# A change to a kernel

A Trainium2 kernel in raw Bass. Each change is traced through the code before it is run; then its result is given, and at the end why.

## The inputs

From the reference program:

~~~python
D_MODEL = 1024
BATCH = 1
SEQ = 256
DEPTH = 2
HEAD_DIM = 64
EPS = 1e-6
N_BRANCH = 3
CONV_WIDTH = D_MODEL
CONV_KERNEL = 31
RET_HEADS = 4
RET_QK_DIM = D_MODEL // RET_HEADS
RET_V_DIM = 2 * RET_QK_DIM
RET_CHUNK = 128
RET_THETA = 10000.0
ATTN_HEADS = D_MODEL // HEAD_DIM
ATTN_KV_HEADS = 4
ATTN_WINDOW = 128
ATTN_BLOCK = 128
ROPE_THETA = 500000.0
ROPE_DIM = HEAD_DIM // 4
IN_SPLITS = (
    2 * CONV_WIDTH,
    CONV_WIDTH,
    RET_HEADS * RET_QK_DIM,
    RET_HEADS * RET_QK_DIM,
    RET_HEADS * RET_V_DIM,
    RET_HEADS * RET_V_DIM,
    ATTN_HEADS * HEAD_DIM,
    ATTN_KV_HEADS * HEAD_DIM,
    ATTN_KV_HEADS * HEAD_DIM,
    ATTN_HEADS * HEAD_DIM,
    N_BRANCH * D_MODEL,
)
IN_WIDTH = sum(IN_SPLITS)
D_MIX = D_MODEL
N_Q_HEADS = 8
N_KV_HEADS = 2
GQA_GROUP = N_Q_HEADS // N_KV_HEADS
D_ATTN = N_Q_HEADS * HEAD_DIM
D_KV = N_KV_HEADS * HEAD_DIM
WINDOW = 128
ATT_BLOCK = 128
N_BUCKETS = 32
MAX_DISTANCE = 128
D_CONV = D_MIX // 4
CONV_WIDTH_2 = 3
def setup_inputs(seed=0):
    out = dict(first_inputs(seed))
    for name, value in second_inputs(seed + 1).items():
        if name != "x":
            out[name + "_2"] = value
    return out
def setup_inputs(seed=0):
    import zlib
    import numpy as np
    out = dict(_drawn_inputs(seed))
    spreads = {}
    factors = {'conv_b': 4.766,
     'conv_ln_g': 7.603,
     'conv_ln_b': 8.0,
     'q_norm_g': 8.0,
     'k_norm_g': 8.0,
     'attn_sink': 8.0,
     'norm1_g_2': 6.029,
     'norm2_g_2': 8.0,
     'q_norm_g_2': 8.0,
     'k_norm_g_2': 8.0,
     'attn_sink_2': 22.073,
     'sgu_b_2': 8.0,
     'out_norm_g_2': 6.944}
    for name, (base, spread) in spreads.items():
        noise = np.random.default_rng([zlib.crc32(name.encode()), seed]).standard_normal(out[name].shape)
        drawn = base * np.exp(spread * noise) if base else spread * noise
        out[name] = __import__('jax').numpy.asarray(drawn.astype(out[name].dtype))
    for name, factor in factors.items():
        out[name] = (out[name] * factor).astype(out[name].dtype)
    return out
~~~

## The kernel

This version passes the check below. Parts that the changes do not touch are left out, as marked.

~~~python
import numpy as np
from contextlib import ExitStack
import concourse.bass as bass
from concourse import mybir
F32 = mybir.dt.float32
F32R = mybir.dt.float32r
U32 = mybir.dt.uint32
ACT = mybir.ActivationFunctionType
ALU = mybir.AluOpType
AX = mybir.AxisListType
P = 128
DEPTH = 2
D = 1024
KT = D // P
T = 256
# ... lines 16 to 59 left out
        elif pair in (1, 4):
            wide("rq", RQ, pair // 3)
        elif pair in (2, 5):
# ... lines 63 to 130 left out
class Steps:
    def __init__(self, engine, sem):
        self.engine, self.sem, self.n = engine, sem, 0
# ... lines 134 to 137 left out
    def wait(self, n=None):
        self.engine.wait_ge(self.sem, self.n if n is None else n)
# ... lines 140 to 177 left out
def first_layer(nc, env, l, inp):
# ... lines 179 to 186 left out
    pb = arena(nc, env["base"], tag)
    n0, n1 = COFF["cosr"][0], COFF["iota"][0]
    CO, PA = env["const1"], env["par1"]
    pb.at[0] = env["base1"]
# ... lines 191 to 203 left out
    pb = arena(nc, env["ring_end"], tag)
# ... lines 205 to 234 left out
    with ExitStack() as cx:
        psA = cx.enter_context(nc.psum_tensor("f_psA" + tag, [P, 4, CH], F32))
# ... lines 237 to 242 left out
        S = {n: cx.enter_context(nc.semaphore("f_" + n + tag)) for n in names}
# ... lines 244 to 264 left out
        with nc.Block() as block:
            @block.sync
            def _(sp):
                for u in range(NRAW, U1 + NRAW):
                    if u == ADA_FROM - 4:
                        sp.wait_ge(G["c_out"], 16)
                        sp.dma_start(c_row[:, :], inp["c_row"]).then_inc(S["in_crow"], 16)
                    a = ada_tile(u + 1)
                    if a is not None:
# ... lines 274 to 277 left out
                        else:
                            sp.wait_ge(S["ada_done"], a - 1)
                        sp.dma_start(ada[a % 2], inp["ada"][l * HALF_MOD + a, :, :]).then_inc(S["in_ada"], 16)
                    if u == U1:
                        sp.wait_ge(S["ada_done"], HALF_MOD)
# ... lines 283 to 291 left out
                if l == 0:
                    sp.wait_ge(S["x_done"], 4)
# ... lines 294 to 468 left out
            def _(act):
                converted = env["heads"]
                def heads(upto):
                    while converted[0] <= g0 + min(upto, U1 + 1):
# ... lines 473 to 476 left out
                        nc.scalar.activation(w_hi[:, g % NW, :], raw[:, g % NRAW, :], ACT.Copy).then_inc(G["hi_ready"], 1)
# ... lines 478 to 483 left out
                def cast_heads(first, dst, banks):
                    for b in range(banks):
                        act.wait_ge(S["small_ready"], first + b + 1)
                        nc.scalar.activation(dst[:, 2 * b:2 * b + 2, :], psS[:, (first + b) % 4, :].rearrange("p (a n) -> p a n", a=2),
                                             ACT.Copy, scale=0.5).then_inc(S["act_hi"], 1)
                heads(0)
                act.wait_ge(G["in_pa"], 16 * (l + 1))
                for kt in range(KT):
                    act.wait_ge(S["small_ready"], small["norm"] + kt // 2 + 1)
                    nc.scalar.activation(h_hi[:, kt, :], psS[:, (small["norm"] + kt // 2) % 4, (kt % 2) * T:(kt % 2 + 1) * T],
                                         ACT.Copy, scale=par["norm_g"][:, kt:kt + 1]).then_inc(S["h_hi_ready"], 1)
                nc.scalar.activation(par["decay"], par["decay"], ACT.Exp).then_inc(S["decay_exp"], 1)
                asq = 0
                for s in steps:
# ... lines 498 to 524 left out
                    elif name == "out0":
                        act.wait_ge(S["m_sum"], j + 1)
                        act.wait_ge(G["unit_done"], done("g0", 3))
                        nc.scalar.activation(h_hi[:, 2 * j:2 * j + 2, :], mf[:, 2 * j:2 * j + 2, :], ACT.Copy, scale=0.5).then_inc(S["m_hi"], 1)
                    elif name == "final":
                        for t in range(NT):
                            act.wait_ge(S["x_done"], 2 * j + t + 1)
# ... lines 532 to 542 left out
                    elif name == "conv_gate":
                        act.wait_ge(S["conv_p"], 1)
                        act.wait_ge(G["unit_done"], done("out1b", 1))
                        nc.scalar.activation(a_hi[:, :, :], cy[:, :, :], ACT.Copy, scale=0.25).then_inc(S["act_hi"], 1)
                    elif name in ("tq", "tk"):
                        m = small[f"tq{j}" if name == "tq" else "tk"]
                        dst = qT if name == "tq" else kT
                        for b in range(2):
# ... lines 551 to 553 left out
                            nc.scalar.activation(dst[:, k:k + 2, :].rearrange("p a n -> p (a n)"), psS[:, (m + b) % 4, :], ACT.Copy).then_inc(S["small_read"], 1)
                    elif name == "rv":
                        act.wait_ge(G["unit_done"], g0 + s["u"] + s["nu"])
                        for t in range(NT):
                            act.wait_ge(S["acc_read"], n + t)
                            nc.scalar.activation(rv[:, j % 2, t, :], psA[:, (n + t) % 4, :], ACT.Copy).then_inc(S["acc_read"], 1)
# ... lines 560 to 573 left out
                    elif name == "attn_probs":
# ... lines 575 to 579 left out
                        for hh in range(2):
                            nc.scalar.activation(pt[:, hh, :], psS[:, 2 + hh, :], ACT.Copy).then_inc(S["pt_read"], 1)
# ... lines 582 to 615 left out
            def _(dve):
# ... lines 617 to 619 left out
                def modulation(u):
                    a = ada_tile(u)
                    if a is not None:
                        if a == 0:
                            dve.wait_ge(S["in_crow"], 16)
                        dve.wait_ge(S["in_ada"], 16 * (a + 1))
                        V.scalar_tensor_tensor(ada[a % 2], ada[a % 2], 1.0, c_row[:, :], ALU.mult, ALU.mult, accum_out=mod[:, l * HALF_MOD + a:l * HALF_MOD + a + 1]).then_inc(S["ada_done"], 1)
# ... lines 627 to 701 left out
                for s in steps:
# ... lines 703 to 712 left out
                    A = [psA[:, (n + t) % 4, :] for t in range(NT)]
                    if name == "glu_a":
                        dve.wait_ge(S["tanh_ready"], tanh_at[n - 1] + 1)
                        for f in range(2):
                            V.scalar_tensor_tensor(vpad[:, 2 * j + f, PADC:PADC + T], tmp[:, tanh_at[n - 1] % 4, f * T:(f + 1) * T], 1.0,
                                                   A[0][:, f * T:(f + 1) * T], ALU.add, ALU.mult).then_inc(S["acc_read"], 1)
                    elif name == "cgate":
                        dve.wait_ge(S["tanh_ready"], tanh_at[n] + 1)
                        V.scalar_tensor_tensor(cg[:, 2 * j:2 * j + 2, :].rearrange("p a n -> p (a n)"), tmp[:, tanh_at[n] % 4, :], 1.0,
                                               A[0], ALU.add, ALU.mult).then_inc(S["acc_read"], 1)
# ... lines 723 to 729 left out
                    elif name in ("aq", "akv"):
# ... lines 731 to 737 left out
                        for t in range(NT):
# ... lines 739 to 748 left out
                            V.tensor_tensor(x, A[t][:, 0:nh * 64].rearrange("p (h n) -> p h n", n=64), r, ALU.mult).then_inc(S["acc_read"], 1)
# ... lines 750 to 768 left out
                    elif name in ("out0", "out1a", "out1b", "out2"):
# ... lines 770 to 775 left out
                        if name == "out2":
                            V.scalar_tensor_tensor(m, g, 1.0, A[0], ALU.add, ALU.mult).then_inc(S["acc_read"], 1)
                        else:
                            w = part[:, j % 2, :]
                            V.scalar_tensor_tensor(w, g, 1.0, A[0], ALU.add, ALU.mult).then_inc(S["acc_read"], 1)
# ... lines 781 to 887 left out
                    elif name == "final":
                        dve.wait_ge(G["in_x"], 16 * (l + 2))
                        for t in range(NT):
# ... lines 891 to 895 left out
                            V.tensor_tensor(x, A[t], x, ALU.add).then_inc(S["x_done"], 1)
# ... lines 897 to 903 left out
def clear_sems(nc, S):
    nums = sorted(s.num for s in S.values())
    first = 0
    for i in range(1, len(nums) + 1):
        if i == len(nums) or nums[i] != nums[i - 1] + 1:
            nc.gpsimd.sem_clear(range(nums[first], nums[i - 1] + 1))
            first = i
def persistent(nc, env, cx, inp):
    pb = arena(nc, (nc.sbuf_base + 31) // 32 * 32)
# ... lines 913 to 976 left out
NE = 128
# ... lines 978 to 1032 left out
MODS = 48
# ... lines 1034 to 1036 left out
    pb = arena(nc, env["base1"])
# ... lines 1038 to 1050 left out
        S = {n: cx.enter_context(nc.semaphore("p_" + n)) for n in names}
# ... lines 1052 to 1100 left out
def second_mixer(nc, env, l, inp):
# ... lines 1102 to 1110 left out
    pb = arena(nc, env["base"], tag)
# ... lines 1112 to 1118 left out
    pb = arena(nc, env["peer_at"], tag)
# ... lines 1120 to 1132 left out
    pb = arena(nc, env["par2_at"] + 896, tag)
# ... lines 1134 to 1149 left out
    with ExitStack() as cx:
        psA = cx.enter_context(nc.psum_tensor("s_psA" + str(l), [P, 4, CH], F32))
# ... lines 1152 to 1157 left out
        S = {n: cx.enter_context(nc.semaphore("s_" + n + str(l))) for n in names}
# ... lines 1159 to 1165 left out
        with nc.Block() as block:
            @block.sync
            def _(sp):
# ... lines 1169 to 1178 left out
                for i in range(RING):
                    sp.dma_start(q_raw[:, i, :], inp["down"][l * ND + i, :, :]).then_inc(Q["raw" + str(i)], 16)
                sp.wait_ge(S["x_done"], 4)
                sp.dma_start(x_dram, Xr[:, :, :]).then_inc(G["x_out"], 16)
            @block.tensor
            def _(pe):
# ... lines 1185 to 1198 left out
                for s in steps:
# ... lines 1200 to 1202 left out
                    if kind in "BC":
# ... lines 1204 to 1206 left out
                        for f in range(2):
                            for kt in range(KT):
                                c = kt * 256
                                if kind == "B":
# ... lines 1211 to 1217 left out
                    elif kind == "A":
# ... lines 1219 to 1238 left out
                    elif kind == "H":
                        u, first = s["u"], name == "outb"
                        if first:
# ... lines 1242 to 1247 left out
                        for t in range(NT):
                            for k in range(4):
                                kt = 4 * first + k
                                for i, (x, w) in enumerate(fp32_pieces(a_hi, a_lo, wh, wl)):
                                    last = nc.tensor.matmul(psA[:, (n_out[j] + t) % 4, :], x[:, kt, t * P:(t + 1) * P], w[:, k * CH:(k + 1) * CH],
                                                            start=first and k == 0 and i == 0, stop=not first and k == 3 and i == 2)
                            if not first and j == 1 and t == 0:
# ... lines 1255 to 1321 left out
            def _(act):
                converted = env["heads"]
                def heads(upto):
                    while converted[0] <= g0 + min(upto, U2 - 1):
# ... lines 1326 to 1328 left out
                        nc.scalar.activation(w_hi[:, g % NW, :], raw[:, g % NRAW, :], ACT.Copy).then_inc(G["hi_ready"], 1)
# ... lines 1330 to 1336 left out
                for name, j in ACT2:
# ... lines 1338 to 1350 left out
                    elif name == "g1":
                        for b in range(2):
                            act.wait_ge(S["g1_ready"], b + 1)
                            nc.scalar.activation(g1[:, b * CH:(b + 1) * CH], psS[:, 2 + b, :], ACT.Copy).then_inc(S["g1_read"], 1)
# ... lines 1355 to 1366 left out
                    elif name == "probs":
# ... lines 1368 to 1370 left out
                        for hh in range(2):
                            nc.scalar.activation(pt[:, hh, :], psS[:, 2 + hh, 0:384], ACT.Copy).then_inc(S["pt_read"], 1)
# ... lines 1373 to 1382 left out
                    elif name == "conv_hi":
                        act.wait_ge(S["c_n"], 1)
                        for k in range(2):
                            nc.scalar.activation(a_hi[:, 4 + k, :], cy[:, k, :], ACT.Copy, scale=par["gain"][:, 4 + k:5 + k]).then_inc(S["a_hi_ready"], 1)
# ... lines 1387 to 1390 left out
                    elif name == "sgu_t":
                        act.wait_ge(S["small_ready"], small["ts"] + 1)
                        for kk in range(2):
                            nc.scalar.activation(a_hi[:, 6 + kk, :], psS[:, small["ts"] % 4, kk * T:(kk + 1) * T], ACT.Copy,
                                                 scale=par["gain"][:, 6 + kk:7 + kk]).then_inc(S["a_hi_ready"], 1)
                    elif name == "attn_t":
                        for i in range(2):
                            act.wait_ge(S["small_ready"], small["ta"] + i + 1)
                            for kk in range(2):
                                kt = 2 * i + kk
                                nc.scalar.activation(a_hi[:, kt, :], psS[:, (small["ta"] + i) % 4, kk * T:(kk + 1) * T], ACT.Copy,
                                                     scale=par["gain"][:, kt:kt + 1]).then_inc(S["a_hi_ready"], 1)
                    elif name == "out":
                        for t in range(NT):
                            act.wait_ge(S["x_done"], 2 * j + t + 1)
                            nc.scalar.activation(sq[:, 2 * j + t, :], Xr[:, t, j * CH:(j + 1) * CH], ACT.Square, scale=1.0 / 32,
                                                 accum_out=xss[:, 2 * j + t:2 * j + t + 1]).then_inc(G["x_sq"], 1)
                            if j == 1:
                                for i in ((1, 2), (0,))[t == 0]:
                                    act.wait_ge(Q["raw" + str(i)], 16)
                                    nc.scalar.activation(q_hi[:, i, :], q_raw[:, i, :], ACT.Copy).then_inc(Q["hi_ready"], 1)
# ... lines 1412 to 1434 left out
            def _(dve):
# ... lines 1436 to 1472 left out
                for name, j in DVE2:
# ... lines 1474 to 1482 left out
                    A = [psA[:, ((n_out[j] if name == "out" else n) + t) % 4, :] for t in range(NT)]
                    if name in ("q", "kvsu"):
# ... lines 1485 to 1491 left out
                        for t in range(NT):
# ... lines 1493 to 1496 left out
                            else:
                                kx = kd[:, t, :].rearrange("p (h c n) -> p h c n", c=2, n=64)
                                x = kx[:, :, 0, :]
                                own.step(V.tensor_copy(av[:, t, :], A[t][:, P:2 * P]))
                                own.step(V.tensor_copy(su[:, t, :], A[t][:, 256:512]))
                            dve.wait_ge(S["a_rstd"], i + 1)
                            r = ARS[:, at[i]:at[i] + nh].rearrange("p (h n) -> p h n", n=1).to_broadcast([P, nh, 64])
                            V.tensor_tensor(x, A[t][:, 0:nh * 64].rearrange("p (h n) -> p h n", n=64), r, ALU.mult).then_inc(S["acc_read"], 1)
# ... lines 1505 to 1511 left out
                    elif name == "sv":
                        x = A[0].rearrange("p (g n) -> p g n", n=64)
# ... lines 1514 to 1518 left out
                    elif name == "ch":
                        V.tensor_copy(ch[:, :, :].rearrange("p a n -> p (a n)"), A[0]).then_inc(S["acc_read"], 1)
# ... lines 1521 to 1523 left out
                    elif name == "cc":
                        dve.wait_ge(S["const_ready"], 2)
                        V.tensor_tensor(zp[:, :, 2:T + 2], A[0].rearrange("p (a n) -> p a n", a=2), ch[:, :, :], ALU.mult).then_inc(S["acc_read"], 1)
# ... lines 1527 to 1540 left out
                    elif name == "cb":
                        y = cy[:, :, :].rearrange("p a n -> p (a n)")
                        V.tensor_tensor(y, A[0], y, ALU.mult).then_inc(S["acc_read"], 1)
# ... lines 1544 to 1616 left out
                    elif name == "out":
                        for t in range(NT):
# ... lines 1619 to 1622 left out
                            V.tensor_tensor(w, A[t], g1[:, c], ALU.mult).then_inc(S["acc_read"], 1)
                            dve.wait_ge(S["acc_read"], n_out[j] + t + 1)
                            V.tensor_tensor(Xr[:, t, c], Xr[:, t, c], w, ALU.add).then_inc(S["x_done"], 1)
                first_rest(0)
                first_tile(nc, dve, env, diag[:, 0, :], S["tile_diag"])
                for i in range(1, RING):
                    first_rest(i)
        clear(nc, S)
# ... lines 1631 to 1651 stand in the diff
    norm_no = env["norm_no"] = env["norm_no"] + 1
    tag = str(l)
    more = l < DEPTH - 1
    Xr, ident, xss, RS, mod, GS2 = env["X"], env["ident"], env["xss"], env["rstd"], env["mods"][l], env["gain2"]
    SH2 = mod[:, 24:32]
# ... lines 1657 to 1663 stand in the diff
    hot_at = pb.at[0]
    hot1 = pb("e_hot1", [P, HOTS, GROUP, NE])
    hot2 = pb("e_hot2", [P, HOTS, GROUP, NE])
# ... lines 1667 to 1669 left out
    A = pb("e_a", [P, NE, T])
# ... lines 1671 to 1673 left out
    after = arena(nc, B_at + NT * D * 4, tag)
    c_row = after("e_crow", [P, D])
    ada = [after("e_ada0", [P, D]), after("e_ada1", [P, D])]
    gact = after("e_gact", [P, 2, T])
# ... lines 1678 to 1685 left out
    late = arena(nc, A_at + FIRST * T * 4, str(l))
    keys = late("e_keys", [P, 16, NE])
    qp = late("e_qp", [P, 2, 2, T])
    sc = late("e_sc", [P, 8, 4, NE])
    sc2 = late("e_sc2", [P, 4, NE])
# ... lines 1691 to 1702 left out
    assert late.at[0] <= A_at + NE * T * 4
    with ExitStack() as cx:
        psN = env["psN"]
# ... lines 1706 to 1712 stand in the diff
        psS = lambda i: ps[:, i % 2, :]
        psW = lambda g: ps[:, g % 4, :].rearrange("p (k n) -> p n k", k=GROUP)
        psY = lambda t, c: ps[:, 2 * t + c, :]
        def lo_wait(engine, i):
            if i < RING:
                engine.wait_ge(Q["lo_first"], i + 1)
            elif i < BY_POOL:
                engine.wait_ge(S["lo_pool"], i + 1 - RING)
            else:
                engine.wait_ge(S["lo_dve"], i + 1 - BY_POOL)
        with nc.Block() as block:
            @block.sync
            def _(sp):
                n1 = COFF["iota"][0]
                def load(i):
                    if i < ND:
                        src = inp["down"][l * ND + i, :, :]
                    else:
                        src = inp["up"][l * NE + (i - ND), :, :]
                    lo_wait(sp, i - RING)
                    sp.dma_start(raw[:, i % RING, :], src).then_inc(raw_in[i % RING], 16)
                sp.dma_start(keys[:, :, :].rearrange("p g t -> p (g t)"), inp["keys"][l, :, :]).then_inc(S["in_keys"], 16)
# ... lines 1735 to 1741 stand in the diff
                        sp.dma_start(Xr[:, :, :], x_dram).then_inc(G["in_x"], 16)
                    a = next_mod(i) if more else None
                    if a is not None:
                        if a >= 2:
                            sp.wait_ge(S["ada_done"], a - 1)
                        sp.dma_start(ada[a % 2][:, :], inp["ada"][MODS + a, :, :]).then_inc(S["in_ada"], 16)
                    load(i)
                    if more and i in NEXT_LOADS:
                        k = NEXT_LOADS.index(i)
                        if k == 0:
                            sp.wait_ge(S["g_lo_ready"], FREE)
                            sp.dma_start(env["par2"], inp["par2"][l + 1, :, :]).then_inc(G["in_pa"], 16)
                        env["load"](sp, DEPTH * U1 + U2 + k)
                if not more:
                    for n in range(4):
                        t, c = divmod(n, 2)
                        sp.wait_ge(S["x_done"], n + 1)
                        sp.dma_start(x_dram[:, t, c * CH:(c + 1) * CH], Xr[:, t, c * CH:(c + 1) * CH]).then_inc(S["out_x"], 16)
                    sp.wait_ge(S["out_x"], 64)
            @block.gpsimd
            def _(pool):
                for i in range(RING, BY_POOL):
                    pool.wait_ge(Q["hi_ready"], i + 1)
                    nc.gpsimd.tensor_tensor(lo[:, i % RING, :], raw[:, i % RING, :], hi[:, i % RING, :].bitcast(F32),
# ... lines 1766 to 1769 left out
            def _(pe):
                def down(n):
                    lo_wait(pe, n)
                    if n >= 4:
                        pe.wait_ge(S["psd_read"], n - 3)
                    r = n % RING
                    for kt in range(KT):
                        c = slice(kt * P, (kt + 1) * P)
                        if n == 0:
                            pe.wait_ge(S["h_lo_ready"], kt + 1)
                        for i, (w, h) in enumerate(fp32_pieces(hi[:, r, c], lo[:, r, c], h_hi[:, kt, :], h_lo[:, kt, :])):
                            last = nc.tensor.matmul(psD(n), w, h, start=kt == 0 and i == 0, stop=kt == KT - 1 and i == 2)
                    last.then_inc(S["unit_done"], 1)
                def scores(h):
                    pe.wait_ge(S["psd_read"], 2 * h + 2)
                    if h >= 2:
                        pe.wait_ge(S["sc_copied"], h - 1)
                    for t in range(NT):
                        for k in range(2):
                            last = nc.tensor.matmul(psS(h)[:, (2 * t + k) * NE:(2 * t + k + 1) * NE], qp[:, h % 2, k, t * P:(t + 1) * P],
                                                    keys[:, 2 * h + k, :], start=True, stop=True)
                    last.then_inc(S["score_mm"], 1)
                def gates(g):
                    pe.wait_ge(S["hot1_ready"], g + 1)
                    pe.wait_ge(S["hot2_ready"], g + 1)
# ... lines 1795 to 1800 stand in the diff
                    last.then_inc(S["w_mm"], 1)
                def up(x):
                    lo_wait(pe, ND + x)
                    pe.wait_ge(S["g_lo_ready"], x + 1)
                    b, r = x % 2, (ND + x) % RING
                    for t in range(NT):
                        tok = slice(t * P, (t + 1) * P)
                        for i, g, w in ((0, g_hi, hi), (1, g_hi, lo), (2, g_lo, hi)):
                            for c in range(2):
                                last = nc.tensor.matmul(psY(t, c), g[:, b, tok], w[:, r, c * CH:(c + 1) * CH],
                                                        start=x == 0 and i == 0, stop=x == NE - 1 and i == 2)
                        if x == NE - 1 and t == 0:
# ... lines 1813 to 1818 left out
                down(0)
                down(1)
                pe.wait_ge(S["in_keys"], 16)
                for h in range(1, 8):
                    down(2 * h)
                    down(2 * h + 1)
# ... lines 1825 to 1831 stand in the diff
                for i in range(3):
# ... lines 1833 to 1844 stand in the diff
                    last = nc.tensor.matmul(psN[:, c // 4, (c % 4) * P:(c % 4 + 1) * P], mod[:, 40 + c:41 + c].to_broadcast([P, P]), ident[:, :],
# ... lines 1846 to 1851 stand in the diff
                    pe.wait_ge(S["tile_diag"], 1)
                    for b in range(4):
                        transpose_tile(nc, env, 0, b, diag[:, 0, :])
            @block.scalar
            def _(act):
                def head(i):
                    act.wait_ge(raw_in[i % RING], 16 * (i // RING + 1))
                    if i >= RING:
                        act.wait_ge(S["unit_done"], i - RING + 1)
                    nc.scalar.activation(hi[:, i % RING, :], raw[:, i % RING, :], ACT.Copy).then_inc(Q["hi_ready"], 1)
                def take(n):
                    act.wait_ge(S["unit_done"], n + 1)
                    x = n - PQ
                    if x < 0:
                        h, k = divmod(n, 2)
                        if h >= 2 and k == 0:
                            act.wait_ge(S["score_mm"], h - 1)
# ... lines 1869 to 1882 stand in the diff
                    act.wait_ge(S["score_mm"], h + 1)
                    nc.scalar.activation(sc[:, h, :, :].rearrange("p a n -> p (a n)"), psS(h), ACT.Copy).then_inc(S["sc_copied"], 1)
                def gated_last(g):
                    k = GROUP - 1
                    t = g * GROUP + k
                    if g >= HOTS:
                        act.wait_ge(S["w_mm"], g - HOTS + 1)
                    row = hot1[:, g % HOTS, k, :]
                    nc.scalar.activation(row, iota[:, :], ACT.Abs, bias=i1T[:, t:t + 1], scale=-1.0).then_inc(S["dist_ready"], 1)
# ... lines 1892 to 1908 stand in the diff
                    nc.scalar.activation(hv[:, kt, :], psN[:, kt // 2, (kt % 2) * T:(kt % 2 + 1) * T], ACT.Identity,
                                         scale=GS2[:, kt:kt + 1], bias=SH2[:, kt:kt + 1]).then_inc(S["hv_ready"], 1)
                for n in range(PQ + FIRST):
                    if n == PQ + FIRST - 4:
                        act.wait_ge(S["t_sub"], 1)
                        nc.scalar.activation(iv[:, 2, :, :], iv[:, 2, :, :], ACT.Exp).then_inc(S["t_exp"], 1)
                    take(n)
                    if 3 <= n <= PQ and (n % 2 or n == PQ):
                        scores_out(n // 2 - 1)
                    head(n + RING)
                act.wait_ge(S["picks_copied"], 3)
                nc.scalar.activation(ngT[:, :], gT[:, :].rearrange("p (g k) -> p g k", k=GROUP)[:, :, GROUP - 1], ACT.Copy, scale=-1.0).then_inc(S["neg_ready"], 1)
                act.wait_ge(S["neg_ready"], 1)
                gated_last(0)
                gated_last(1)
                for g in range(GROUPS):
# ... lines 1925 to 1938 stand in the diff
                        weighted_head(0)
                weighted_head(1)
                for x in range(NE):
                    if x + 2 < NE:
                        weighted_head(x + 2)
                    if x + RING < NE:
                        head(ND + x + RING)
                    if more and x in (NE - 10, NE - 8):
                        g = env["heads"][0]
                        act.wait_ge(env["raw_in"][g % env["NRAW"]], 16 * (g // env["NRAW"] + 1))
                        nc.scalar.activation(env["w_hi"][:, g % env["NW"], :], env["raw"][:, g % env["NRAW"], :], ACT.Copy).then_inc(G["hi_ready"], 1)
                        env["heads"][0] += 1
                    if x == FREE + 4:
                        act.wait_ge(S["gate_mm"], 1)
                        act.wait_ge(S["g_lo_ready"], FREE)
                        nc.scalar.activation(gate[:, :].rearrange("p (a n) -> p a n", a=2), psN[:, 0:2, :], ACT.Copy).then_inc(S["gate_ready"], 1)
                if more:
                    for n in range(4):
                        t, c = divmod(n, 2)
                        act.wait_ge(S["x_done"], n + 1)
# ... lines 1959 to 1961 left out
            def _(dve):
# ... lines 1963 to 1965 left out
                def choose(h):
# ... lines 1967 to 1979 left out
                    for t in range(NT):
                        first = tv[:, 0, t, h, :].rearrange("p (a c) -> p a c", c=1).to_broadcast([P, 16, 16])
                        second = tv[:, 1, t, h, :].rearrange("p (a c) -> p a c", a=1).to_broadcast([P, 16, 16])
                        own.step(V.tensor_tensor(cand[:, t, :].rearrange("p (a c) -> p a c", a=16), first, second, ALU.add))
# ... lines 1984 to 2012 left out
                def gated(g):
                    if g >= HOTS:
                        dve.wait_ge(S["w_mm"], g - HOTS + 1)
                    for k in range(GROUP - 1):
                        t = g * GROUP + k
                        ins = V.tensor_scalar(hot1[:, g % HOTS, k, :], iota[:, :], i1T[:, t:t + 1], gT[:, t:t + 1], ALU.is_equal, ALU.mult)
                    ins.then_inc(S["hot1_ready"], 1)
                    tokens = slice(g * GROUP, (g + 1) * GROUP)
                    V.tensor_tensor(hot2[:, g % HOTS, :, :], iota[:, :].rearrange("p (a n) -> p a n", a=1).to_broadcast([P, GROUP, NE]),
# ... lines 2022 to 2030 stand in the diff
                        V.tensor_tensor(lo[:, i % RING, :], raw[:, i % RING, :], hi[:, i % RING, :].bitcast(F32), ALU.subtract).then_inc(S["lo_dve"], 1)
                def modulation(i):
                    a = next_mod(i) if more else None
                    if a is not None:
                        if a == 0:
                            dve.wait_ge(S["in_crow"], 16)
                        dve.wait_ge(S["in_ada"], 16 * (a + 1))
                        V.scalar_tensor_tensor(ada[a % 2][:, :], ada[a % 2][:, :], 1.0, c_row[:, :], ALU.mult, ALU.mult,
                                               accum_out=env["mods"][l + 1][:, a:a + 1]).then_inc(S["ada_done"], 1)
# ... lines 2040 to 2046 stand in the diff
                dve.wait_ge(G["x_rstd"], NT * norm_no)
                V.tensor_scalar(diag[:, 1, :], ident[:, :], RS[:, 1:2], None, ALU.mult).then_inc(S["diag_ready"], 1)
                for kt in range(KT):
# ... lines 2050 to 2061 left out
                own.link(V.tensor_reduce(esum[:, :], e, AX.X, ALU.add))
                own.link(V.reciprocal(esum[:, :], esum[:, :]))
                V.tensor_tensor(e, e, esum[:, :].rearrange("p (a c) -> p a c", c=1).to_broadcast([P, 16, 16]), ALU.mult).then_inc(S["iv_ready"], 1)
                for i, dst in enumerate((i1T, i2T, gT)):
# ... lines 2066 to 2091 stand in the diff
                    if n == ND - 1:
                        weighted_rest(0)
                weighted_rest(1)
                for x in range(NE):
                    if x + 2 < NE:
                        weighted_rest(x + 2)
                    rest(ND + x + RING)
                    modulation(ND + x + 3)
# ... lines 2100 to 2106 left out
                dve.wait_ge(S["gate_ready"], 1)
                dve.wait_ge(S["half_done"], 1)
                dve.wait_ge(G["in_x"], 16 * (DEPTH + 2 + l))
                for n in range(5):
                    if n == 2:
                        dve.wait_ge(S["unit_done"], NU)
                    if n < 4:
                        t, c = divmod(n, 2)
                        cols = slice(c * CH, (c + 1) * CH)
                        V.tensor_tensor(prod[:, t, cols], psY(t, c), gate[:, cols], ALU.mult).then_inc(S["prod_done"], 1)
                    if n:
                        t, c = divmod(n - 1, 2)
                        cols = slice(c * CH, (c + 1) * CH)
                        dve.wait_ge(S["prod_done"], n)
                        V.tensor_tensor(Xr[:, t, cols], Xr[:, t, cols], prod[:, t, cols], ALU.add).then_inc(S["x_done"], 1)
# ... lines 2122 to 2125 left out
def program(nc, inp):
    env = dict(xd=inp["out"], bias_rows=inp["bias_rows"])
    with ExitStack() as cx:
# ... lines 2129 to 2132 left out
        for l in range(DEPTH):
            with ExitStack() as layer:
                names = "raw0 raw1 raw2 hi_ready lo_first".split()
# ... lines 2136 to 2139 left out
def unit_array(w, r0, c0, layout):
    tiles, cols = (4, 512) if layout == "A" else (8, 256)
# ... lines 2142 to 2181 left out
def second_arrays(c_2, rel_bias_2, w_ada_2, b_ada_2, norm1_g_2, norm2_g_2, w_in_2, q_norm_g_2, k_norm_g_2, attn_sink_2,
# ... lines 2183 to 2187 left out
    ada = np.empty((DEPTH * MODS, P, D), f)
    par = np.empty((DEPTH, P, P2N), f)
    for l in range(DEPTH):
        for u, (w, r0, c0, layout) in enumerate(SRC2):
            ws2[l * U2 + u] = unit_array(weights[w][l], r0, c0, layout)
        ada[l * MODS:(l + 1) * MODS] = w_ada_2[l].T.reshape(MODS, P, D)
# ... lines 2194 to 2207 left out
    return dict(c=np.tile(c_2[0], (P, 1)),
                rel=rel_bias_2, pick=pick, ada=ada, par2=par,
                sgw=np.ascontiguousarray(sgu_w_2.transpose(0, 3, 1, 2).reshape(DEPTH, P, 4 * P)),
                keys=np.ascontiguousarray(peer_sub_keys_2.transpose(0, 4, 1, 2, 3).reshape(DEPTH, P, 16 * NE)),
                down=np.concatenate([peer_wq_2.reshape(DEPTH, KT, P, PQ, P).transpose(0, 3, 2, 1, 4).reshape(DEPTH, PQ, P, D),
                                     peer_down_2.reshape(DEPTH, NE, NE, KT, P).transpose(0, 1, 4, 3, 2).reshape(DEPTH, NE, P, D)],
                                    axis=1).reshape(DEPTH * ND, P, D),
                up=peer_up_2.reshape(DEPTH * NE, NE, D)), ws2
# ... lines 2216 to 2237 left out
~~~

## The check

Each version is built for the chip and then run in the instruction-level simulator with its race detector on. The run must end, and the outputs must be finite and agree with the reference within bounds. A version can fail by a data race, a semaphore race, a deadlock, NaN or inf, wrong values, a read of memory that it has not written, or a refusal by the build. The simulator fills memory that was never written with NaN and refuses most reads of bytes that still belong to an earlier tile.

## Change 1, to the kernel above

~~~diff
--- before.py
+++ after.py
@@ -1631,21 +1631,24 @@
 PQ = 16
 ND = PQ + NE
 NU = ND + NE
-FIRST = 56
-STAGED = 11
+FIRST = 45
+SLOTS = 11
 GROUP = 4
 GROUPS = T // GROUP
 HOTS = 3
 RING = 3
 BY_POOL = PQ + FIRST + RING
-def staged_after(g):
-    n = (g + 1) * STAGED // GROUPS
-    return PQ + FIRST + n - 1 if n > g * STAGED // GROUPS else None
-ADA_UNIT = PQ + FIRST + STAGED + 8
+INSIDE = GROUPS
+def gelu_tiles(g):
+    return FIRST + max(0, g - 1)
+def gates_before(j):
+    return min(T, GROUP * (j + 2))
+ADA_UNIT = PQ + FIRST + INSIDE + 5
+ADA_SPAN = PQ + 2 * NE - 4 - ADA_UNIT
 def next_mod(i):
     k = i - ADA_UNIT
-    a = k * MODS // 176
-    return a if 0 <= a < MODS and (k == 0 or (k - 1) * MODS // 176 < a) else None
+    a = k * MODS // ADA_SPAN
+    return a if 0 <= a < MODS and (k == 0 or (k - 1) * MODS // ADA_SPAN < a) else None
 NEXT_LOADS = [ND + 84 + 9 * k for k in range(4)]
 def peer(nc, env, l, inp):
     x_dram, G, Q = env["xd"], env["G"], env["Q"]
@@ -1657,7 +1660,7 @@
     h_hi, h_lo = env["h_hi"], env["h_lo"]
     pb = arena(nc, env["X_at"], tag)
     B_at = pb.at[0]
-    B = pb("e_b", [P, STAGED, T])
+    B = pb("e_b", [P, SLOTS, T])
     i1T, i2T, gT = (pb("e_" + n, [P, T]) for n in ("i1T", "i2T", "gT"))
     ngT = pb("e_ngT", [P, GROUPS])
     iota = pb("e_iota", [P, P])
@@ -1706,7 +1709,7 @@
         ps = cx.enter_context(nc.psum_tensor("e_ps" + str(l), [P, 4, CH], F32))
         names = """in_const in_keys diag_ready half_done tile_diag hv_ready h_lo_ready norm_mm lo_pool lo_dve unit_done psd_read score_mm sc_copied
             dve_step t_sub t_exp iv_ready picks_mm picks_copied hot1_ready hot2_ready hot1_act dist_ready neg_ready w_mm w_read_dve w_read_act
-            staged_mult weighted g_hi_ready g_lo_ready gate_mm gate_ready prod_done x_done out_x in_crow in_ada ada_done""".split()
+            weighted g_hi_ready g_lo_ready gate_mm gate_ready prod_done x_done out_x in_crow in_ada ada_done""".split()
         S = {n: cx.enter_context(nc.semaphore("e_" + n + str(l))) for n in names}
         raw_in = [Q["raw0"], Q["raw1"], Q["raw2"]]
         psD = lambda n: psN[:, n % 4, 0:T]
@@ -1735,7 +1738,7 @@
                 sp.dma_start(iota[:, :], inp["consts"][:, n1:n1 + P]).then_inc(S["in_const"], 16)
                 for i in range(RING, NU):
                     if i == ADA_UNIT:
-                        sp.wait_ge(S["staged_mult"], 1)
+                        sp.wait_ge(S["weighted"], INSIDE)
                         if more:
                             sp.dma_start(c_row[:, :], inp["c_row"]).then_inc(S["in_crow"], 16)
                     if i == ADA_UNIT + 4:
@@ -1795,6 +1798,7 @@
                     pe.wait_ge(S["hot1_act"], g + 1)
                     if g >= 4:
                         pe.wait_ge(S["w_read_act"], g - 3)
+                        pe.wait_ge(S["w_read_dve"], g - 3)
                     for k in range(GROUP):
                         last = nc.tensor.matmul(ps[:, g % 4, k * NE:(k + 1) * NE], hot2[:, g % HOTS, k, :], hot1[:, g % HOTS, k, :],
                                                 start=True, stop=True)
@@ -1825,7 +1829,7 @@
                     scores(h - 1)
                 down(PQ)
                 scores(7)
-                for n in range(PQ + 1, PQ + FIRST):
+                for n in range(PQ + 1, PQ + FIRST - 1):
                     down(n)
                 pe.wait_ge(S["sc_copied"], 8)
                 pe.wait_ge(S["iv_ready"], 1)
@@ -1833,12 +1837,11 @@
                     for t in range(NT):
                         last = nc.tensor.transpose(ps[:, i, t * P:(t + 1) * P], iv[:, i, t, :], ident[:, :])
                     last.then_inc(S["picks_mm"], 1)
+                down(PQ + FIRST - 1)
                 for g in range(GROUPS):
                     gates(g)
-                    n = staged_after(g)
-                    if n is not None:
-                        down(n)
-                for n in range(PQ + FIRST + STAGED, ND):
+                    down(PQ + FIRST + g)
+                for n in range(PQ + FIRST + INSIDE, ND):
                     down(n)
                 pe.wait_ge(S["psd_read"], ND)
                 for c in range(KT):
@@ -1846,6 +1849,7 @@
                                             start=True, stop=True)
                 last.then_inc(S["gate_mm"], 1)
                 pe.wait_ge(S["w_read_act"], GROUPS)
+                pe.wait_ge(S["w_read_dve"], GROUPS)
                 for x in range(NE):
                     up(x)
                 if more:
@@ -1869,14 +1873,20 @@
                         ins = nc.scalar.activation(qp[:, h % 2, k, :], psD(n), ACT.Copy)
                     elif x < FIRST:
                         ins = nc.scalar.activation(A[:, x, :], psD(n), ACT.Gelu)
-                    elif x < FIRST + STAGED:
-                        if x == FIRST:
+                    elif x < FIRST + INSIDE:
+                        j = x - FIRST
+                        ready = gates_before(j)
+                        if j == 0:
                             act.wait_ge(G["x_out"], 16 * (l + 2))
-                        ins = nc.scalar.activation(B[:, x - FIRST, :], psD(n), ACT.Gelu)
+                        if j >= SLOTS:
+                            act.wait_ge(S["weighted"], j - SLOTS + 1)
+                        ins = nc.scalar.activation(B[:, j % SLOTS, 0:ready], psD(n)[:, 0:ready], ACT.Gelu)
+                        if ready < T:
+                            ins = nc.scalar.activation(A[:, x, ready:T], psD(n)[:, ready:T], ACT.Gelu)
                     else:
-                        w = x - FIRST - STAGED
+                        w = x - FIRST - INSIDE
                         if w >= 2:
-                            act.wait_ge(S["weighted"], w - 1)
+                            act.wait_ge(S["weighted"], INSIDE + w - 1)
                         ins = nc.scalar.activation(gact[:, w % 2, :], psD(n), ACT.Gelu)
                     ins.then_inc(S["psd_read"], 1)
                 def scores_out(h):
@@ -1892,17 +1902,16 @@
                     act.wait_ge(S["dist_ready"], g + 1)
                     nc.scalar.activation(row, row, ACT.Relu, bias=gT[:, t:t + 1], scale=ngT[:, g:g + 1]).then_inc(S["hot1_act"], 1)
                 def to_a(g):
-                    act.wait_ge(S["w_read_dve"], g + 1)
-                    nc.scalar.activation(A[:, FIRST:NE, g * GROUP:(g + 1) * GROUP], psW(g)[:, FIRST:NE, :], ACT.Copy).then_inc(S["w_read_act"], 1)
+                    x = gelu_tiles(g)
+                    act.wait_ge(S["w_mm"], g + 1)
+                    nc.scalar.activation(A[:, x:NE, g * GROUP:(g + 1) * GROUP], psW(g)[:, x:NE, :], ACT.Copy).then_inc(S["w_read_act"], 1)
                 def weighted_head(x):
                     if x >= 2:
                         act.wait_ge(S["unit_done"], ND + x - 1)
-                    if x < FIRST:
+                    if x < FIRST + INSIDE:
                         act.wait_ge(S["w_read_dve"], GROUPS)
-                    elif x < FIRST + STAGED:
-                        act.wait_ge(S["staged_mult"], 1)
-                    else:
-                        act.wait_ge(S["weighted"], x - FIRST - STAGED + 1)
+                    if x >= FIRST:
+                        act.wait_ge(S["weighted"], x - FIRST + 1)
                     nc.scalar.activation(g_hi[:, x % 2, :], A[:, x, :], ACT.Copy).then_inc(S["g_hi_ready"], 1)
                 for kt in range(KT):
                     act.wait_ge(S["norm_mm"], kt // 2 + 1)
@@ -1925,14 +1934,11 @@
                     if g + 2 < GROUPS:
                         gated_last(g + 2)
                     to_a(g)
-                    n = staged_after(g - 1) if g else None
-                    if n is not None:
+                    if g:
+                        n = PQ + FIRST + g - 1
                         take(n)
                         head(n + RING)
-                n = staged_after(GROUPS - 1)
-                take(n)
-                head(n + RING)
-                for n in range(PQ + FIRST + STAGED, ND):
+                for n in range(PQ + FIRST + INSIDE - 1, ND):
                     take(n)
                     head(n + RING)
                     if n == ND - 2:
@@ -2022,9 +2028,16 @@
                                     i2T[:, tokens].rearrange("p (a n) -> p a n", n=1).to_broadcast([P, GROUP, NE]),
                                     ALU.is_equal).then_inc(S["hot2_ready"], 1)
                 def into_a(g):
+                    x = gelu_tiles(g)
                     dve.wait_ge(S["w_mm"], g + 1)
-                    a = A[:, 0:FIRST, g * GROUP:(g + 1) * GROUP]
-                    V.tensor_tensor(a, psW(g)[:, 0:FIRST, :], a, ALU.mult).then_inc(S["w_read_dve"], 1)
+                    dve.wait_ge(S["psd_read"], PQ + x)
+                    a = A[:, 0:x, g * GROUP:(g + 1) * GROUP]
+                    V.tensor_tensor(a, psW(g)[:, 0:x, :], a, ALU.mult).then_inc(S["w_read_dve"], 1)
+                def gate_early(j):
+                    x, ready = FIRST + j, gates_before(j)
+                    dve.wait_ge(S["psd_read"], PQ + x + 1)
+                    a = A[:, x, 0:ready]
+                    V.tensor_tensor(a, a, B[:, j % SLOTS, 0:ready], ALU.mult).then_inc(S["weighted"], 1)
                 def rest(i):
                     if BY_POOL <= i < NU:
                         dve.wait_ge(Q["hi_ready"], i + 1)
@@ -2040,7 +2053,7 @@
                 def weigh(n):
                     x = n - PQ
                     dve.wait_ge(S["psd_read"], n + 1)
-                    V.tensor_tensor(A[:, x, :], A[:, x, :], gact[:, (x - FIRST - STAGED) % 2, :], ALU.mult).then_inc(S["weighted"], 1)
+                    V.tensor_tensor(A[:, x, :], A[:, x, :], gact[:, (x - FIRST - INSIDE) % 2, :], ALU.mult).then_inc(S["weighted"], 1)
                 def weighted_rest(x):
                     dve.wait_ge(S["g_hi_ready"], x + 1)
                     V.tensor_tensor(g_lo[:, x % 2, :], A[:, x, :], g_hi[:, x % 2, :].bitcast(F32), ALU.subtract).then_inc(S["g_lo_ready"], 1)
@@ -2066,26 +2079,15 @@
                     dve.wait_ge(S["picks_mm"], i + 1)
                     V.tensor_copy(dst[:, :], ps[:, i, 0:T]).then_inc(S["picks_copied"], 1)
                 dve.wait_ge(S["picks_copied"], 3)
-                dve.wait_ge(S["psd_read"], PQ + FIRST)
-                for g in range(GROUPS):
-                    gated(g)
-                    if g >= 2:
+                for g in range(GROUPS + 3):
+                    if g < GROUPS:
+                        gated(g)
+                    if 2 <= g < GROUPS + 2:
                         into_a(g - 2)
-                    n = staged_after(g - 4) if g >= 4 else None
-                    if n is not None:
-                        rest(n + RING)
-                into_a(GROUPS - 2)
-                into_a(GROUPS - 1)
-                for g in range(GROUPS - 4, GROUPS):
-                    n = staged_after(g)
-                    if n is not None:
-                        rest(n + RING)
-                dve.wait_ge(S["w_read_act"], GROUPS)
-                first = PQ + FIRST + STAGED
-                dve.wait_ge(S["psd_read"], first)
-                a = A[:, FIRST:FIRST + STAGED, :]
-                V.tensor_tensor(a, a, B[:, :, :], ALU.mult).then_inc(S["staged_mult"], 1)
-                for n in range(first, ND):
+                    if g >= 3:
+                        gate_early(g - 3)
+                        rest(PQ + FIRST + g - 3 + RING)
+                for n in range(PQ + FIRST + INSIDE, ND):
                     weigh(n)
                     rest(n + RING)
                     modulation(n + 3)
~~~

### Trace

1. Hunks in order.
 - Constants: `FIRST` goes 56→45, `SLOTS`=11 and `INSIDE`=64 are new. `BY_POOL`=64, `ADA_UNIT`=130, `ADA_SPAN`=138.
 - `B` keeps its 11 KiB. Semaphore `staged_mult` goes.
 - SP waits `weighted` ≥ 64 at unit 130.
 - PE: `gates` and the `up` prologue gain `w_read_dve`. `down(60)` moves behind the transposes. One `down` follows every `gates`.
 - ACT: `take` splits a Gelu between `B` and `A`. `to_a` waits `w_mm` instead of `w_read_dve`. `weighted_head` waits differently, and the take loop shifts.
 - DVE: `into_a` gets a growing tile range. `gate_early` is new. The `psd_read`, `w_read_act` and staged multiply block goes.

2. Does each (tile, token group) get gate times Gelu exactly once? Let tile x=45+j, so `ready`=4(j+2).
 - `to_a(g)` copies tiles from `FIRST + max(0, g - 1)`, which reaches tile x for g ≤ j+1, tokens below 4(j+2). `into_a(g)` multiplies tile x for g ≥ j+2, tokens from 4(j+2), where `A[:, x, ready:T]` holds Gelu.
 - j=0: ready 8, groups 0 and 1 are copied.
 - j=30: ready 128, groups 0..31 are copied.
 - j=62 and 63: ready 256, no A part; `to_a(63)` starts at tile 107, which is j=62.
 - `gate_early(j)` multiplies tokens 0:ready. Tiles 109..127 are fully copied and go through `weigh`. Every element is covered once.

3. Does ACT order support this? Iteration g does `to_a(g)`, then `take(60+g)`, tile 44+g, j=g-1. So tile j is taken after `to_a(j+1)`, its last copy. `into_a(g)` waits `psd_read` ≥ 60+g for g ≥ 1, the take of tile 43+g, its last tile. `into_a(0)` waits 61, the take of tile 44. `gate_early(j)` waits `PQ + x + 1`, and that take follows all copies of the tile on ACT, whose queue the Trainium skill's PSUM page calls strict FIFO. Queue order alone is not completion, so the removed `w_read_act` wait leans on ACT completing in sequence. The passing `gated` puts one increment on the last of three DVE instructions and so leans on the same property on its engine. The two Gelus under one `psd_read` lean on it too. Nothing printed contradicts it for ACT, but this remains a risk.

4. Does the B ring hold? For j ≥ 11 ACT waits `weighted` ≥ j-10, which is `gate_early(j-11)` done. j=11 waits 1 and reuses slot 0; j=63 waits 53 and reuses slot 8. Slot 0 at j=0 waits `x_out`. The read range equals the written range 0:ready.

5. Is there a cycle? Take a middle g.
 - PE `gates(g)` needs `hot1_ready` g+1 (DVE trip g), `hot1_act` g+1 (ACT trip g-2), `w_read_act` g-3 (`to_a(g-4)`) and `w_read_dve` g-3 (`into_a(g-4)`, DVE trip g-2).
 - DVE trip g-1 needs `w_mm` g-2, the take of unit 57+g (ACT trip g-3) and head 60+g (the same trip). Those need `down(57+g)`, issued after `gates(g-4)`.
 - `down(61+g)` needs `rest(61+g)`, DVE trip g, whose inputs are `take(58+g)` and `head(61+g)` at ACT trip g-2, and `w_mm` g-1. It also needs `psd_read` 58+g. All of these rest on PE work issued before `gates(g)`.
 - Start: `down(60)` waits behind `iv_ready`, which needs `t_exp`, issued by ACT at n=57 before `take(60)`. `sc_copied` 8 comes at n=16.
 - End: DVE trip 65 does `into_a(63)`, and trip 66 does `gate_early(63)` and `rest(127)`; the next loop begins with `weigh(125)`, `rest(128)`. ACT resumes at 124. No unit is skipped and no cycle appears.

6. Overlays. From B_at: B 0..11264, i1T to 12288, i2T to 13312, gT to 14336, ngT to 14592, iota to 15104, hot1 to 21248, hot2 to 27392. `after`: c_row 8192..12288, ada0 to 16384, ada1 to 20480, gact to 22528. gact overlaps the hot rows. Its first write, `take(125)`, waits for unit 125, behind `gates(63)` on PE, where matmuls complete in program order. c_row and ada follow `weighted` ≥ 64, so the last `gate_early`, and through `w_mm` the last hot reads, are over. The same wait covers the Xr reload at 134.

7. `late` now starts at tile 45, with more room. Keys, qp and sc lie under tiles 45 upward; tiles below 45 are the only A writes until `picks_copied` ≥ 3. That wait is after the transposes and choices, so the early `to_a(0)` finds them dead. The contents of lines 1691 to 1702 are not shown. The pool handles lo for 3..63 and DVE starts `rest` at 64, so the handover matches `lo_wait`.

8. Modulation: a=0 at 130, a=1 at 133, a=47 at k=136, unit 266, below 272. SP for a waits `ada_done` a-1, tile a-2, at least five units earlier. `modulation(i)` follows `rest(i)` in both loops. The 48 columns are all produced.

9. PSUM: `to_a(g)` and `into_a(g)` both wait `w_mm` g+1 and read bank g%4 at disjoint columns, and nothing orders the two. For g=5 `into_a` waits `psd_read` 65, satisfied before `to_a(5)`, so they can overlap. The skill's PSUM page says ACT and DVE reads of one bank and quadrant collide on silicon, reads included. Does the check refuse that? Both are reads, so no byte depends on their order. In the passing `kvsu` branch DVE copies from A[t] before the `a_rstd` wait, which suggests overlap with the statistics reader, but that reader is in left-out lines. This stays open. PE writes into the bank are held by both read semaphores, in `gates` and before `up`.

10. Later readers of A: `weighted_head(x)` waits `w_read_dve` 64 for x<109 and `weighted` x-44 from x=45. x=45 waits 1, x=108 waits 64, x=109 waits 65, which is `weigh(125)`. gact reuse waits 64+w-1, matching the two slots. The ACT and DVE writes into A stay on disjoint tiles at every overlap.

11. Weighing: arithmetic, slots, overlays and progress all close. The riskiest new access is the pair of unordered reads of `psW(g)`; the writer is closed off by `pe.wait_ge(S["w_read_dve"], g - 3)`. If the check counts read against read as a bank conflict, the failure would be a data race. Otherwise the version is forecast to pass, which is the likelier case.

Verdict before the run: it passes the check (chance of passing: 70 in 100).

### Result

The version failed with a data race.

~~~text
PsumBankConflict: PSUM bank conflict (core 0): DVE READ(e_ps0) and the earlier Activation READ(e_ps0) both use PSUM bank 4, partitions 0-31, and nothing orders them: the earlier instruction is Activation instruction #719 and engine DVE is only synchronized with Activation instructions through #714.
Prior Instruction I-20208 : ACT Activation wait:S[e_w_mm0]>=1 out=[dt.float32@e_a0_12841_set+11520:[[32768, 128], [256, 83], [1, 4]]] in=[dt.float32@e_ps0_set+45:[[2048, 128], [1, 83], [128, 4]], 0, 1, 0] func=ActivationFunctionType.Copy  update:S[e_w_read_act0]++1
Current Instruction I-22445 : DVE TensorTensor wait:S[e_psd_read0]>=61 out=[dt.float32@e_a0_12841_set:[[32768, 128], [256, 45], [1, 4]]] in=[dt.float32@e_ps0_set:[[2048, 128], [1, 45], [128, 4]], dt.float32@e_a0_12841_set:[[32768, 128], [256, 45], [1, 4]]] op=AluOpType.mult  update:S[e_w_read_dve0]++1
~~~

## Trying a fix

Step 9 already found this. I-20208 is `to_a(0)`, reading 83 tiles after `w_mm` 1; I-22445 is `into_a(0)`, reading 45 tiles after `psd_read` 61, and DVE is synchronized with Activation only through #714, not #719. The repair orders these reads of bank 4.

~~~diff
--- before.py
+++ after.py
@@ -1904,5 +1904,5 @@
                 def to_a(g):
                     x = gelu_tiles(g)
-                    act.wait_ge(S["w_mm"], g + 1)
+                    act.wait_ge(S["w_read_dve"], g + 1)
                     nc.scalar.activation(A[:, x:NE, g * GROUP:(g + 1) * GROUP], psW(g)[:, x:NE, :], ACT.Copy).then_inc(S["w_read_act"], 1)
                 def weighted_head(x):
~~~

`w_read_dve` g+1 comes after `into_a(g)`, itself after `w_mm` g+1, so every pair of reads is ordered. The new risk is a cycle. For g ≥ 1 `into_a(g)` needs `psd_read` 60+g, from `take(59+g)` in ACT trip g-1; DVE trip g+1 needs `head(62+g)`, also trip g-1. At g=0 `take(60)` precedes the loop. No cycle appears; a fault in left-out overlays or in same-engine ordering could still show. Chance of passing: 85 in 100.

The patched version passed the check.

The run confirms the order `to_a(g)` behind `into_a(g)`; no chip ran it. The patch cures the fault, giving up the overlap of the two reads and the `w_mm` wait. The two added PE waits on `w_read_dve` are now redundant. The forecast's "For g ≥ 1" holds from g=2: at g=1, `take(60)` and `head(63)` precede the ACT loop, and DVE trip 2 has no `rest`.

## Why change 1 failed

The deciding rule is in the Trainium skill's PSUM page: ScalarE and VectorE may not use one bank and quadrant at the same time, reads and disjoint columns included. Before the change, `act.wait_ge(S["w_read_dve"], g + 1)` in `to_a` kept them apart. That page reports `PSUM_COLLISION`, status 1004 and mostly wrong data for colliding reads, so a chip would be harmed where the two overlap (not run).

The trace in hindsight. Step 9 went wrong in its conclusion. It found the exact pair and cited the collision rule, then argued "Both are reads, so no byte depends on their order" and left the matter open. That test fits a byte race, not a bank conflict, and the page it cited counts reads against reads. The `kvsu` branch was taken as a sign that such overlap passes, although its other reader was not shown to be unordered.

Step 9 used g=5; group 0 already shows the gap, since `take(60)`, which satisfies its `psd_read` wait, comes ahead of `to_a(0)`.

Step 11 then treated a missing order as a mere condition on how the check counts. The recounts that the patched version rests on, in steps 2, 4 and 5, hold.

To carry over. When a change drops a wait between an ACT and a DVE access to PSUM, even if it adds a wait on their common producer, check whether both engines can then be in the same bank and quadrant together. Disjoint columns and read-only access do not excuse it.
